# A change to a kernel

A Trainium2 kernel in raw Bass. Each change is traced through the code before it is run; then its result is given, and at the end why.

## The inputs

From the reference program:

~~~python
D_MODEL = 2048
BATCH = 1
SEQ = 256
DEPTH = 1
CHUNK = 64
Q_BLOCK = 128
N_MIXERS = 3
RMS_EPS = 1e-6
SB_HEADS = 16
SB_HEAD_DIM = D_MODEL // SB_HEADS
HG_HEADS = 16
HG_KEY_DIM = D_MODEL // HG_HEADS
HG_VAL_DIM = D_MODEL // HG_HEADS
HG_WIDTH = HG_HEADS * HG_KEY_DIM
MLA_HEADS = 16
MLA_NOPE = 128
MLA_ROPE = 64
MLA_V = 128
MLA_Q_RANK = 768
MLA_KV_RANK = 512
ROPE_THETA = 10000.0
D_FF = 4 * D_MODEL
LEFT_CHUNKS = 8
BAND = LEFT_CHUNKS + 1
MIX_WIDTH = D_MODEL
ATTN_WIDTH = MIX_WIDTH // 2
POOL_WIDTH = MIX_WIDTH - ATTN_WIDTH
HEAD_DIM = 128
N_HEADS = ATTN_WIDTH // HEAD_DIM
REL_CLIP = 128
POOL_WINDOWS = (2, 4, 8, 16)
N_POOL_GROUPS = len(POOL_WINDOWS)
POOL_GROUP = POOL_WIDTH // N_POOL_GROUPS
IN_WIDTH = 3 * ATTN_WIDTH + POOL_WIDTH
D_FF_2 = 5632
CONV_WIDTH = 3
NORM_EPS = 1e-6
_drawn_inputs = setup_inputs
def setup_inputs(seed=0):
    out = dict(first_inputs(seed))
    for name, value in second_inputs(seed + 1).items():
        if name != "x":
            out[name + "_2"] = value
    return out
def setup_inputs(seed=0):
    import zlib
    import numpy as np
    out = dict(_drawn_inputs(seed))
    spreads = {}
    factors = {'norm_mix': 3.372,
     'norm_mlp': 2.848,
     'pre_mix_g_2': 3.315,
     'rel_bias_2': 4.647,
     'pool_scale_2': 3.78,
     'post_mix_g_2': 3.456,
     'pre_ffn_g_2': 3.311,
     'conv_b_2': 6.974,
     'post_ffn_g_2': 4.804}
    for name, (base, spread) in spreads.items():
        noise = np.random.default_rng([zlib.crc32(name.encode()), seed]).standard_normal(out[name].shape)
        drawn = base * np.exp(spread * noise) if base else spread * noise
        out[name] = __import__('jax').numpy.asarray(drawn.astype(out[name].dtype))
    for name, factor in factors.items():
        out[name] = (out[name] * factor).astype(out[name].dtype)
    return out
~~~

## The kernel

This version passes the check below. Parts that the changes do not touch are left out, as marked.

~~~python
import concourse.bass as bass
from concourse import mybir
from contextlib import ExitStack
F32 = mybir.dt.float32
F32R = mybir.dt.float32r
ALU = mybir.AluOpType
ACT = mybir.ActivationFunctionType
KT = 16
TOK = 256
STRIP = 512
NRAW = 6
NW = 5
LEAD = NW - 1
EPS = 1e-6
QSCALE = 128.0 ** -0.5
WINDOWS = (2, 4, 8, 16)
class Queue:
    def __init__(self, name, sem):
        self.name, self.sem, self.count, self.items, self.met = name, sem, 0, [], {}
    def waits(self, tokens):
        for sem, value in tokens:
            if self.met.get(sem.name, 0) < value:
                self.met[sem.name] = value
                self.items.append(lambda eng, s=sem, v=value: eng.wait_ge(s, v))
    def op(self, fn, *tokens):
        self.waits(tokens)
        self.count += 1
        self.items.append(lambda eng: fn(eng).then_inc(self.sem, 1))
        return (self.sem, self.count)
    def dma(self, out, in_, sem, total, *tokens):
        self.waits(tokens)
        self.items.append(lambda eng: eng.dma_start(out, in_).then_inc(sem, 16))
        return (sem, total)
# ... lines 34 to 36 left out
def build(nc, A, out):
    with ExitStack() as ctx:
        def sb(name, shape, dt=F32):
            return ctx.enter_context(nc.sbuf_tensor(name, shape, dt))
        def sem(name):
            return ctx.enter_context(nc.semaphore(name))
        xT = sb("xT", [128, KT, TOK])
        QK = sb("QK", [128, 4096])
        raw = sb("raw", [128, NRAW * 1024])
        Wh = sb("Wh", [128, NW, 1024], F32R)
        Wl = sb("Wl", [128, NW, 1024], F32R)
        T0 = sb("T0", [128, 4, TOK])
        T1 = sb("T1", [128, 4, TOK])
        zs = sb("zs", [128, 1536])
        E = sb("E", [128, 1536])
# ... lines 52 to 62 stand in the diff
        def area(*specs):
            with ExitStack() as phase:
                return [phase.enter_context(nc.sbuf_tensor(n, sh, dt)) for n, sh, dt in specs]
        def attention_area(n):
# ... lines 67 to 73 stand in the diff
        A2, vb2, oHL2 = attention_area(2)
        hid2, = area(("hid2", [128, 24, 2 * TOK], F32R))
        xn = QK[:, :].rearrange("p (t n) -> p t n", t=2)
        qk = QK[:, :].rearrange("p (g w h q) -> p g w h q", g=2, w=2, h=4)
        mT = QK[:, :].rearrange("p (t q) -> p t q", t=KT)
        Bt = vb2[:, :].rearrange("p (h k) -> p h k", h=8)
        vbv = {n: v[:, :].rearrange("p (j t n) -> p j t n", j=2, t=2) for n, v in ((1, vb1), (2, vb2))}
        rawv = raw[:, :].rearrange("p (s n) -> p s n", s=NRAW)
        stage = raw[:, 0:4096].rearrange("p (t n) -> p t n", t=2)
        Z3 = zs[:, :].rearrange("p (h q) -> p h q", h=4)
        E3 = E[:, :].rearrange("p (h q) -> p h q", h=4)
        Z4 = zs[:, 0:1024].rearrange("p (t q) -> p t q", t=4)
        E4 = E[:, 0:1024].rearrange("p (t q) -> p t q", t=4)
        PE = Queue("pe", sem("s_pe"))
        AC = Queue("act", sem("s_act"))
        DV = Queue("dve", sem("s_dve"))
        PO = Queue("pool", sem("s_pool"))
# ... lines 91 to 97 stand in the diff
            return q.op(lambda e: e.tensor_tensor(o, a, b, op), *w)
        def stt(o, a, s, b, op0, op1, w=()):
            return DV.op(lambda e: e.scalar_tensor_tensor(out=o, in0=a, scalar=s, in1=b, op0=op0, op1=op1), *w)
        def ts(o, a, s1, s2, op0, op1=None, w=()):
            if op1 is None:
                return DV.op(lambda e: e.tensor_scalar(o, a, s1, None, op0), *w)
            return DV.op(lambda e: e.tensor_scalar(o, a, s1, s2, op0, op1), *w)
        def mm(e, o, l, r, start, stop):
            return e.matmul(o, l, r, start=start, stop=stop, skip_group_check=True)
        def rows4(r):
            return r[:, :].unsqueeze(1).broadcast_to([128, 4, TOK])
        free = {n: [] for n in ("T0", "T1", "E", "zs", "set0", "set1", "mT", "qk0", "qk1")}
# ... lines 110 to 113 left out
        def side_set():
            return 1 - now[0], free[f"set{1 - now[0]}"]
        c_id0 = PO.op(lambda e: e.memset(ident[:, :], 0.0))
        c_tr0 = PO.op(lambda e: e.memset(tri[:, :], 1.0))
        c_one = PO.op(lambda e: e.memset(ones[:, :], 1.0))
        c_ident = PO.op(lambda e: e.affine_select(out=ident[:, :], in_=ident[:, :], compare_op=ALU.not_equal, fill=1.0,
                                                  base=0, pattern=[[-1, 128]], channel_multiplier=1), c_id0)
        c_tri = PO.op(lambda e: e.affine_select(out=tri[:, :], in_=tri[:, :], compare_op=ALU.is_ge, fill=0.0,
                                                base=0, pattern=[[-1, 128]], channel_multiplier=1), c_tr0)
        V = T1[:, :, :].rearrange("p t q -> p (t q)")
        vec = V[:, 0:640].rearrange("p (j n) -> p j n", j=5)
        x_in = A["x"]
        tx = [[SP.dma(xn[:, t, c * 1024:(c + 1) * 1024], x_in[0, t * 128:(t + 1) * 128, c * 1024:(c + 1) * 1024],
                      s_x[2 * c + t], 16) for t in range(2)] for c in range(2)]
# ... lines 128 to 134 stand in the diff
            SP.dma(vec[row:row + src.shape[0], 0, :], src, s_vec, 0)
            row += src.shape[0]
        SP.dma(vec[0:88, 1:4, :], A["conv_w_2"][0].rearrange("j (t p) -> t j p", p=128), s_vec, 0)
        SP.dma(vec[0:88, 4, :], A["conv_b_2"].rearrange("o (t p) -> (o t) p", p=128), s_vec, 0)
# ... lines 139 to 146 stand in the diff
            def f(e):
                for j in range(8):
                    for t in range(2):
                        r = tp(e, ps[s][:, j // 2, (j % 2) * 256 + t * 128:(j % 2) * 256 + t * 128 + 128],
                               xn[:, t, (half * 8 + j) * 128:(half * 8 + j + 1) * 128])
                return r
            k = PE.op(f, *w, *tx[half], c_ident)
            for c in range(2):
                a = half * 8 + 4 * c
                t = DV.op(lambda e, a=a, c=c: e.tensor_copy(xT[:, a:a + 4, :].rearrange("p t q -> p (t q)"),
                                                  ps[s][:, 2 * c:2 * c + 2, :].rearrange("p b n -> p (b n)")), k)
                t_xT[a:a + 4] = [t] * 4
            free[f"set{s}"] = [t]
# ... lines 160 to 219 stand in the diff
                t_aHL[j] = split_tile(aHL[:, j, :], xT[:, j, :], G["mix"][:, j:j + 1], [t_xT[j], t_g])
        pieces = []
        def strip(w, col, ks, mov, tok, evac, kind="T", koff=0):
            for n, kp in enumerate(ks):
                src = w[kp * 256:(kp + 1) * 256, col:col + STRIP].rearrange("(t p) n -> p t n", p=128)
                pieces.append(dict(src=src, shape=2, mov=mov, kt=2 * (kp - koff), tok=tok, kind=kind, first=n == 0,
                                   last=n == len(ks) - 1, evac=evac))
# ... lines 227 to 234 stand in the diff
            dst = T1[:, :, :] if dst is None else dst
            a = act(T0[:, :, :], ps[s][:, :, TOK:2 * TOK], w=[k, *free["T0"]])
            b = tt(DV, dst, ps[s][:, :, 0:TOK], T0[:, :, :], ALU.add, w=[a, k, *w])
            free["T0"], free[f"set{s}"] = [b], [b]
            return b
        def add_to(dst, s, k, w=()):
            a = tt(DV, dst, dst, ps[s][:, :, TOK:2 * TOK], ALU.add, w=[k, *w])
            b = tt(DV, dst, dst, ps[s][:, :, 0:TOK], ALU.add, w=[a])
            free[f"set{s}"] = [b]
            return b
        def split_block(dst, src, w, wd=()):
# ... lines 246 to 248 left out
        t_oHL = [None] * KT
        q_t, k_t, v_t, s_t, a_t = {}, {}, {}, {}, {}
        vfree, afree = {0: [], 1: []}, {0: [], 1: []}
        def evac_qk(which, g, scale, r, rtok):
            def f(s, k):
                b = common(s, k, w=free["T1"])
                c = stt(qk[:, g % 2, which, :, :], T1[:, :, :], scale, rows4(r), ALU.mult, ALU.mult,
                        w=[b, state[rtok], *free[f"qk{g % 2}"]])
                free["T1"] = [c]
                (k_t if which else q_t)[g] = c
            return f
        def evac_v(g, blk):
# ... lines 261 to 267 stand in the diff
        def keep_past(buf, w):
            for b in (0, 2):
                v = buf[:, :, b * 128:(b + 1) * 128]
                x = PO.op(lambda e, v=v: e.affine_select(out=v, in_=v, compare_op=ALU.is_gt, fill=0.0, base=0,
                                                         pattern=[[0, 4], [1, 128]], channel_multiplier=-1), *w)
# ... lines 273 to 277 left out
                def m(e):
                    for h in range(4):
                        mm(e, ps[s][:, h, 0:256], kk[:, h, 0:128], q[:, h, :], True, True)
                        r = mm(e, ps[s][:, h, 256:384], kk[:, h, 128:256], q[:, h, 128:256], True, True)
                    return r
# ... lines 283 to 292 left out
        def sb_weights(g):
            def f():
                s, w = side_set()
                dst = A1[:, g % 2, :, :]
                def m(e):
                    for h in range(4):
                        mm(e, ps[s][:, h, 0:256], tri[:, :], E3[:, h, 0:256], True, False)
                        mm(e, ps[s][:, h, 128:256], ones[:, :], E3[:, h, 256:384], False, True)
                        r = mm(e, ps[s][:, h, 256:384], tri[:, :], E3[:, h, 256:384], True, True)
                    return r
                k = PE.op(m, s_t[g], c_tri, c_one, *w)
                free["E"] = [k]
                d = tt(DV, dst, Z3, ps[s][:, :, 0:384], ALU.subtract, w=[k, *afree[g % 2]])
                free[f"set{s}"], free["zs"] = [d], [d]
                d = act(dst, dst, ACT.Exp, w=[d])
                a_t[g] = keep_past(dst, [d])
            return f
        def values(g, blk):
            def f():
                s, w = side_set()
                A_, v, oHL = (A1, vbv[1], oHL1) if blk == 1 else (A2, vbv[2], oHL2)
                def m(e):
                    for h in range(4):
                        c = slice(h * 128, (h + 1) * 128)
                        mm(e, ps[s][:, h, 0:256], v[:, g % 2, 0, c], A_[:, g % 2, h, 0:256], True, False)
                        r = mm(e, ps[s][:, h, 128:256], v[:, g % 2, 1, c], A_[:, g % 2, h, 256:384], False, True)
                    return r
                k = PE.op(m, v_t[g], a_t[g], *w)
                vfree[g % 2], afree[g % 2] = [k], [k]
                hi = act(oHL[:, 4 * g:4 * g + 4, 0:TOK], ps[s][:, :, 0:TOK], w=[k])
                lo = tt(DV, oHL[:, 4 * g:4 * g + 4, TOK:2 * TOK], ps[s][:, :, 0:TOK],
                        oHL[:, 4 * g:4 * g + 4, 0:TOK].bitcast(F32), ALU.subtract, w=[hi, k])
                free[f"set{s}"] = [hi, lo]
                t_oHL[4 * g:4 * g + 4] = [[hi, lo]] * 4
            return f
        ALL8 = list(range(8))
        w_qkv = A["sb_w_qkv"][0]
        first = {}
        for g in range(4):
            for which, name in enumerate("qk"):
                first[name, g] = strip(w_qkv, which * 2048 + g * STRIP, ALL8, aHL, t_aHL,
                                       evac_qk(which, g, 1.0 if which else QSCALE, r_a, "r1"))
            first["v", g] = strip(w_qkv, 4096 + g * STRIP, ALL8, aHL, t_aHL, evac_v(g, 1), kind="N")
# ... lines 336 to 346 stand in the diff
            after(first["v", g] + 1, sb_scores(g))
            after(first["v", g] + 6, sb_weights(g))
            after((first["q", g + 1] if g < 3 else first["o"]) + 2, values(g, 1))
        def evac_residual(s4, gain=None):
            def f(s, k):
                x4 = xT[:, 4 * s4:4 * s4 + 4, :]
                b = add_to(x4, s, k)
                if gain is None:
                    return
                def tiles(a):
# ... lines 357 to 363 stand in the diff
            return f
        for s4 in range(4):
            strip(A["sb_w_o"][0], s4 * STRIP, ALL8, oHL1, t_oHL, evac_residual(s4, "mlp"))
        t_hid = [None] * 24
        def evac_relu(t0):
            def f(s, k):
                b = common(s, k, w=free["T1"])
                c = stt(T1[:, :, :], T1[:, :, :], 0.0, rows4(r_b), ALU.max, ALU.mult, w=[b, state["r2"]])
                d = act(T0[:, :, :], T1[:, :, :], ACT.Square, w=[c, *free["T0"]])
                t = split_block(hid1[:, t0:t0 + 4, :], T0[:, :, :], [d, k])
                free["T0"], free["T1"] = t, [d]
                t_hid[t0:t0 + 4] = [t] * 4
            return f
        def load_bias(s, k):
            src = bass.AP(tensor=A["rel_rows"].tensor, offset=1, ap=[[1, 128], [385, 8], [1, 256]])
# ... lines 379 to 384 left out
            def m(e):
                for j in range(4):
                    r = mm(e, ps[s][:, j, :], tri[:, :], vb2[:, j * 512:(j + 1) * 512], True, True)
                return r
# ... lines 389 to 393 left out
        at = 0
        for c, n in enumerate((6, 5, 5)):
# ... lines 396 to 399 left out
            for s4 in range(4):
                ev = evac_residual(s4, "in2" if c == 2 else None)
                if c == 2 and s4 == 3:
                    ev = (lambda ev: lambda s, k: (ev(s, k), load_bias(s, k)))(ev)
                strip(w2, s4 * STRIP, list(range(2 * at, 2 * (at + n))), hid1, t_hid, ev, koff=2 * at)
            at += n
        def norm_x(q):
            def f():
                for j in range(4 * q, 4 * q + 4):
# ... lines 409 to 415 stand in the diff
        def evac_pool(u):
            def f(s, k):
                b = common(s, k, w=free["T1"])
                un, bufs = E4, [T1, T0]
                def windows():
                    c = tt(PO, un, T1[:, :, :], rows4(r_b), ALU.mult, w=[b, state["r4"], *free["E"]])
                    w0, src = [c, *free["T0"]], un
                    for i in range(2 * u + 2):
                        sh = 1 << i
                        a = 2 if i == 2 * u + 1 else 0
                        dst = bufs[i % 2]
                        x = tt(PO, dst[:, a:4, sh:TOK], src[:, a:4, sh:TOK], src[:, a:4, 0:TOK - sh], ALU.add, w=w0)
                        y = PO.op(lambda e, dst=dst, src=src, a=a, sh=sh: e.tensor_copy(dst[:, a:4, 0:sh], src[:, a:4, 0:sh]), *w0)
                        w0, src = [x, y], dst
                    free["T0"], free["T1"], free["E"] = w0, w0, w0
                    later(2 if u == 0 else 5, lambda: means(w0))
                def means(w0):
                    t = []
                    for j in range(2):
                        g = 2 * u + j
                        tiles = slice(2 * j, 2 * j + 2)
                        B = bufs[g % 2]
# ... lines 438 to 442 left out
                    last = []
# ... lines 444 to 452 left out
            def f(s, k):
                b = common(s, k, w=free["T1"])
                free["T1"] = []
                for m in range(4):
                    n = 4 * j + m
                    t_oHL[8 + n] = split_tile(oHL2[:, 8 + n, :], T1[:, m, :], G["pool"][:, n:n + 1], [b])
                    free["T1"] = free["T1"] + t_oHL[8 + n]
            return f
        w_in = A["w_in_2"][0]
        first2 = {}
        u0 = strip(w_in, 3072, ALL8, aHL, t_aHL, evac_pool(0))
        strip(w_in, 3072 + STRIP, ALL8, aHL, t_aHL, evac_pool(1))
        for g in range(2):
            first2["q", g] = strip(w_in, g * STRIP, ALL8, aHL, t_aHL, evac_qk(0, g, QSCALE, r_b, "r4"))
            if g == 0:
                for j in range(2):
                    src = A["pool_w_2"][0][2 * j:2 * j + 2].rearrange("g (t p) n -> p (g t) n", p=128)
                    pieces.append(dict(src=src, shape=4, mov=oHL2, kt=4 * j, tok=t_pool, kind="P", first=True, last=True,
                                       evac=evac_mix(j)))
# ... lines 472 to 479 left out
        def sm_scores(g):
            def f():
# ... lines 482 to 484 left out
                def m(e):
                    for h in range(4):
                        mm(e, ps[s][:, h, 0:128], q[:, h, 0:128], kk[:, h, 0:128], True, True)
                        r = mm(e, ps[s][:, h, 128:384], q[:, h, 128:256], kk[:, h, :], True, True)
                    return r
                k = PE.op(m, q_t[g], k_t[g], *w)
                free[f"qk{g % 2}"] = [k]
                b0 = tt(DV, Z3[:, :, 0:128], ps[s][:, :, 0:128], B4[:, :, 128:256], ALU.add, w=[k, state["bias"], *free["zs"]])
# ... lines 493 to 518 left out
        def sm_turn(g):
            def f():
                s, w = side_set()
                def m(e):
                    for h in range(4):
                        for b in range(3):
                            r = tp(e, ps[s][:, h, b * 128:(b + 1) * 128], Z3[:, h, b * 128:(b + 1) * 128])
                    return r
                k = PE.op(m, *s_t[g], c_ident, *w)
                free["zs"] = [k]
                a_t[g] = act(A2[:, g % 2, :, :], ps[s][:, :, 0:384], w=[k])
                free[f"set{s}"] = [a_t[g]]
            return f
        for g in range(2):
# ... lines 533 to 579 stand in the diff
                C, name = (E4, "E") if which else (Z4, "zs")
                n0 = which * 44 + 4 * j
                def scaled():
                    u = tt(PO, T1[:, :, :], T1[:, :, :], rows4(r_b), ALU.mult, w=[b, state["r6"]])
                    free["T1"] = [u]
                    later(1, lambda: newest(u))
# ... lines 586 to 593 left out
                last = []
# ... lines 595 to 601 left out
                def gated(c):
                    if not which:
                        state["gelu"] = act(Z4, Z4, ACT.Gelu_apprx_tanh, w=[c])
                        return
                    g = tt(PO, E4, E4, Z4, ALU.mult, w=[c, state["gelu"]])
                    free["zs"] = [g]
                    def halves():
                        t = split_block(hid2[:, t0:t0 + 4, :], E4, [g, k])
# ... lines 610 to 653 stand in the diff
                s, w = side_set()
                def m(e):
                    for t in range(2):
                        for j in range(8):
                            r = tp(e, ps[s][:, 2 * t + j // 4, (j % 4) * 128:(j % 4 + 1) * 128],
                                   xT[:, 8 * c + j, t * 128:(t + 1) * 128])
                    return r
                k = PE.op(m, *w)
                for t in range(2):
                    x = act(x3n[:, t, c * 1024:(c + 1) * 1024], ps[s][:, 2 * t:2 * t + 2, :].rearrange("p b n -> p (b n)"), w=[k])
# ... lines 664 to 669 stand in the diff
            for j in range(n):
                for which in range(2):
                    i = strip(wu, which * 5632 + (at + j) * STRIP, ALL8, aHL, t_aHL, evac_conv(at + j, which, 4 * j))
# ... lines 673 to 682 stand in the diff
        def load(i):
            if i < N:
                p = pieces[i]
                dst = rawv[:, i % NRAW, :].rearrange("p (t n) -> p t n", t=p["shape"])
                w = [t_lo[i - NRAW]] if i >= NRAW else []
                t_load[i] = SP.dma(dst, p["src"], s_raw[i % NRAW], 16 * (i // NRAW + 1), *w)
        def split(i):
            if i < N:
                w = [t_load[i]] + ([t_pe[i - NW]] if i >= NW else [])
                t_hi[i] = act(Wh[:, i % NW, :], rawv[:, i % NRAW, :], w=w)
                t_lo[i] = tt(DV, Wl[:, i % NW, :], rawv[:, i % NRAW, :], Wh[:, i % NW, :].bitcast(F32), ALU.subtract,
                             w=[t_hi[i], *w])
                load(i + NRAW)
# ... lines 696 to 701 stand in the diff
                        x = mov[:, kt + t, :]
                        for m in range(4):
                            c = slice(t * 512 + m * 128, t * 512 + (m + 1) * 128)
# ... lines 705 to 719 stand in the diff
                            for t in range(2):
                                c = slice((2 * g + t) * 256 + m * 128, (2 * g + t) * 256 + (m + 1) * 128)
                                x = mov[:, kt + 2 * g + t, :]
                                mm(e, P[:, 2 * g + m, :], wh[:, c], x, t == 0, False)
                                r = mm(e, P[:, 2 * g + m, 0:TOK], wl[:, c], x[:, 0:TOK], False, t == 1)
# ... lines 725 to 731 stand in the diff
        split(0)
        turn_x(1)
        first_tiles(4, 8)
        split(1)
        first_tiles(8, 12)
        split(2)
        first_tiles(12, KT)
        split(3)
        for g, win in enumerate(WINDOWS):
            DV.op(lambda e, g=g, win=win: e.memset(ic16[:, g, :], 1.0 / win))
            t_ms = (DV.sem, DV.count)
            for t in range(win - 1):
                t_ic = DV.op(lambda e, g=g, t=t: e.memset(ic16[:, g, t:t + 1], 1.0 / (t + 1)), t_ms)
        cur = None
        for i in range(N):
            p = pieces[i]
            place[0] = i
            split(i + LEAD)
# ... lines 750 to 772 stand in the diff
        @block.sync
        def _(eng):
            SP.replay(eng)
        @block.scalar
        def _(eng):
            AC.replay(eng)
        @block.vector
        def _(eng):
            DV.replay(eng)
        @block.gpsimd
        def _(eng):
            PO.replay(eng)
        @block.tensor
        def _(eng):
# ... lines 787 to 790 left out
def kernel(**inputs):
# ... lines 792 to 797 left out
    rows = _np.asarray(inputs["rel_bias_2"])[0, :, ::-1]
# ... lines 799 to 807 left out
~~~

## The check

Each version is built for the chip and then run in the instruction-level simulator with its race detector on. The run must end, and the outputs must be finite and agree with the reference within bounds. A version can fail by a data race, a semaphore race, a deadlock, NaN or inf, wrong values, a read of memory that it has not written, or a refusal by the build. The simulator fills memory that was never written with NaN and refuses most reads of bytes that still belong to an earlier tile.

## Change 1, to the kernel above

~~~diff
--- before.py
+++ after.py
@@ -52,11 +52,11 @@
         ident = sb("ident", [128, 128])
         tri = sb("tri", [128, 128])
         ones = sb("ones", [128, 128])
-        gains = sb("gains", [128, 136])
+        gains = sb("gains", [128, 120])
         conv = sb("conv", [128, 4, 88])
         r_a = sb("r_a", [128, TOK])
         r_b = sb("r_b", [128, TOK])
-        rs = sb("rs", [128, 12])
+        rs = sb("rs", [128, 24])
         small = sb("small", [128, 16])
         ic16 = sb("ic16", [128, 4, 16])
         ps = [ctx.enter_context(nc.psum_tensor(f"ps{i}", [128, 4, 512], F32)) for i in range(2)]
@@ -67,7 +67,7 @@
             return area((f"A{n}", [128, 2, 4, 384], F32), (f"vb{n}", [128, 4096 // 2], F32),
                         (f"oHL{n}", [128, KT, 2 * TOK], F32R))
         aHL, = area(("aHL", [128, KT, 2 * TOK], F32R))
-        x3n, yn = area(("x3n", [128, 2, 2048], F32), ("yn", [128, 2, 2048], F32))
+        x3n, g_row = area(("x3n", [128, 2, 2048], F32), ("g_row", [128, 2048], F32))
         sb("front", [128, 8192])
         A1, vb1, oHL1 = attention_area(1)
         hid1, = area(("hid1", [128, 24, 2 * TOK], F32R))
@@ -91,7 +91,7 @@
         SP = Queue("sp", None)
         s_raw = [sem(f"s_raw{i}") for i in range(NRAW)]
         s_x = [sem(f"s_x{i}") for i in range(4)]
-        s_vec, s_bt, s_out = sem("s_vec"), sem("s_bt"), sem("s_out")
+        s_vec, s_bt, s_gr, s_out = sem("s_vec"), sem("s_bt"), sem("s_gr"), sem("s_out")
         def act(o, i, f=ACT.Copy, w=(), **kw):
             return AC.op(lambda e: e.activation(o, i, f, **kw), *w)
         def tt(q, o, a, b, op, w=()):
@@ -128,7 +128,7 @@
         row = 0
         vec_loads = 0
         for name in ("norm_mix", "norm_mlp", "final_norm", "pre_mix_g_2", "post_mix_g_2", "pre_ffn_g_2",
-                     "post_ffn_g_2", "pool_scale_2"):
+                     "pool_scale_2"):
             a = A[name]
             src = a.rearrange("(t p) -> t p", p=128) if len(a.shape) == 1 else a.rearrange("o (t p) -> (o t) p", p=128)
             vec_loads += 1
@@ -139,8 +139,8 @@
         t_vec = (s_vec, 16 * (vec_loads + 2))
         def tp(e, o, i, n=128):
             return e.transpose(o, i, ident[0:n, 0:n])
-        G = {n: gains[:, 16 * j:16 * j + 16] for j, n in enumerate(("mix", "mlp", "final", "pre2", "post2", "ffn", "pffn"))}
-        G["pool"], G["in2"] = gains[:, 112:120], gains[:, 120:136]
+        G = {n: gains[:, 16 * j:16 * j + 16] for j, n in enumerate(("mix", "mlp", "final", "pre2", "post2", "ffn"))}
+        G["pool"], G["in2"] = gains[:, 96:104], gains[:, 104:120]
         t_xT = [None] * KT
         def turn_x(half):
             s, w = next_set()
@@ -160,60 +160,74 @@
         turn_x(0)
         s, w = next_set()
         def f(e, s=s):
-            tp(e, ps[s][:, 0, 0:120], vec[0:120, 0, :], 120)
+            tp(e, ps[s][:, 0, 0:104], vec[0:104, 0, :], 104)
             for j in range(4):
                 r = tp(e, ps[s][:, 1, j * 88:(j + 1) * 88], vec[0:88, 1 + j, :], 88)
             return r
         k = PE.op(f, t_vec, c_ident)
-        t_g = DV.op(lambda e, s=s: e.tensor_copy(gains[:, 0:120], ps[s][:, 0, 0:120]), k)
+        t_g = DV.op(lambda e, s=s: e.tensor_copy(gains[:, 0:104], ps[s][:, 0, 0:104]), k)
         t_cv = DV.op(lambda e, s=s: e.tensor_copy(conv[:, :, :].rearrange("p j n -> p (j n)"), ps[s][:, 1, 0:352]), k)
-        t_gG = DV.op(lambda e: e.tensor_tensor(gains[:, 120:136], gains[:, 32:48], gains[:, 48:64], ALU.mult), t_g)
+        t_gG = DV.op(lambda e: e.tensor_tensor(gains[:, 104:120], gains[:, 32:48], gains[:, 48:64], ALU.mult), t_g)
         free[f"set{s}"], free["T1"] = [t_cv], [k]
         t_aHL = [None] * KT
         def split_tile(dst, src, gain, w, wd=()):
             h = act(dst[:, 0:TOK], src, w=w, scale=gain)
             l = stt(dst[:, TOK:2 * TOK], src, gain, dst[:, 0:TOK].bitcast(F32), ALU.mult, ALU.subtract, w=[h, *w, *wd])
             return [h, l]
-        def squares(strip, src, w, q=None, odd=None):
-            q = q or PO
+        def squares(strip, src, w, odd=None):
             name, B = (odd or ("T1", T1)) if strip % 2 else ("E", E4)
             a = act(B[:, :, :], src, ACT.Square, w=[*w, *free[name]])
-            b = tt(q, B[:, 0:2, :], B[:, 0:2, :], B[:, 2:4, :], ALU.add, w=[a])
-            c = tt(q, Z4[:, strip, :], B[:, 0, :], B[:, 1, :], ALU.add, w=[b, *free["zs"]])
+            b = tt(PO, B[:, 0:2, :], B[:, 0:2, :], B[:, 2:4, :], ALU.add, w=[a])
+            if strip == 0:
+                c = tt(PO, Z4[:, 0, :], B[:, 0, :], B[:, 1, :], ALU.add, w=[b, *free["zs"]])
+            else:
+                b = tt(PO, B[:, 0, :], B[:, 0, :], B[:, 1, :], ALU.add, w=[b])
+                c = tt(PO, Z4[:, 0, :], Z4[:, 0, :], B[:, 0, :], ALU.add, w=[b, state["sum"]])
             free[name] = [c]
-            state["squared"] = a
-            return c
+            state["sum"] = c
         rc_a, rc_b = rs[:, 8:10], rs[:, 10:12]
-        def rms(parts, col, row=None, times=None):
-            s, fr = side_set()
-            def f(e):
-                for t in range(2):
-                    for j in range(4):
-                        r = mm(e, ps[s][:, 0, t:t + 1], Z4[:, j, t * 128:(t + 1) * 128], ones[:, 0:1], j == 0, j == 3)
-                return r
-            k = PE.op(f, *parts, *fr, c_one)
-            free["zs"] = [k]
-            mean, root, y, h = (rs[:, 2 * j:2 * j + 2] for j in range(4))
-            v = ts(mean, ps[s][:, 0, 0:2], 1.0 / 2048, EPS, ALU.mult, ALU.add, w=[k])
-            p = act(root, mean, ACT.Sqrt, w=[v])
-            a = DV.op(lambda e: e.reciprocal(y, root), p)
+        row_sums = rs[:, 12:20].rearrange("p (t j) -> p t j", t=2)
+        def root(col, total, w, times=None, meanwhile=None):
+            mean, r, y, h = (rs[:, 2 * j:2 * j + 2] for j in range(4))
+            v = ts(mean, total, 1.0 / 2048, EPS, ALU.mult, ALU.add, w=w)
+            p = act(r, mean, ACT.Sqrt, w=[v])
+            if meanwhile:
+                meanwhile()
+            a = DV.op(lambda e: e.reciprocal(y, r), p)
             a = tt(DV, h, y, y, ALU.mult, w=[a])
             a = tt(DV, h, h, mean, ALU.mult, w=[a])
             a = ts(h, h, -0.5, 1.5, ALU.mult, ALU.add, w=[a])
             a = tt(DV, col, y, h, ALU.mult, w=[a])
-            free[f"set{s}"] = [v]
             if times is not None:
                 a = tt(DV, col, col, times, ALU.mult, w=[a])
-            if row is None:
-                return a, None
-            D = E[:, 0:TOK]
+            return v, a
+        def rms(col, times=None):
+            s, fr = side_set()
+            def f(e):
+                for t in range(2):
+                    r = mm(e, ps[s][:, 0, t:t + 1], Z4[:, 0, t * 128:(t + 1) * 128], ones[:, 0:1], True, True)
+                return r
+            k = PE.op(f, state["sum"], *fr, c_one)
+            free["zs"] = [k]
+            v, a = root(col, ps[s][:, 0, 0:2], [k], times)
+            free[f"set{s}"] = [v]
+            return a
+        def diagonal(col, a):
+            D = zs[:, 512:512 + TOK]
             for t in range(2):
-                d = ts(D[:, t * 128:(t + 1) * 128], ident[:, :], col[:, t:t + 1], None, ALU.mult, w=[a, c_ident, *free["E"]])
-            k = PE.op(lambda e: mm(e, ps[s][:, 1, 0:TOK], ones[:, :], D, True, True), d, v)
-            x = act(row[:, :], ps[s][:, 1, 0:TOK], w=[k])
-            free[f"set{s}"], free["E"] = [x], [k]
-            return a, x
-        parts = [None] * 4
+                d = ts(D[:, t * 128:(t + 1) * 128], ident[:, :], col[:, t:t + 1], None, ALU.mult, w=[a, c_ident, *free["zs"]])
+            return D, d
+        def spread(col, a, row):
+            D, d = diagonal(col, a)
+            def turned():
+                s, fr = side_set()
+                k = PE.op(lambda e: mm(e, ps[s][:, 1, 0:TOK], ones[:, :], D, True, True), d, *fr)
+                x = act(row[:, :], ps[s][:, 1, 0:TOK], w=[k])
+                free[f"set{s}"], free["zs"] = [x], [k]
+                return x
+            return turned
+        def ready_sqrt():
+            act(rs[:, 20:21], ones[:, 0:1], ACT.Sqrt, w=[c_one])
         state = {}
         def first_tiles(a, b):
             for j in range(a, b):
@@ -227,8 +241,9 @@
             return len(pieces) - len(ks)
         jobs = {}
         place = [0]
-        def after(i, job):
-            jobs.setdefault(i, []).append(job)
+        def after(i, job, ahead=False):
+            at = jobs.setdefault(i, [])
+            at.insert(0 if ahead else len(at), job)
         def later(n, job):
             after(place[0] + n, job)
         def common(s, k, dst=None, w=()):
@@ -261,7 +276,7 @@
             def f(s, k):
                 col, tok = (rc_a, state["r1c"]) if blk == 1 else (rc_b, state["r4c"])
                 for t in range(2):
-                    a = act(vbv[blk][:, g % 2, t, :], ps[s][:, t, :], w=[k, tok, *vfree[g % 2]], scale=col[:, t:t + 1])
+                    a = act(vbv[blk][:, g % 2, t, :], ps[s][:, t, :], w=[k[t], tok, *vfree[g % 2]], scale=col[:, t:t + 1])
                 free[f"set{s}"] = [a]
                 v_t[g] = a
             return f
@@ -336,11 +351,15 @@
         first["o"] = len(pieces)
         def r_job(name, col, row, times=None):
             def f():
-                state[name + "c"], state[name] = rms(parts, col, row, times)
+                state[name + "c"] = rms(col, times)
+                turned = spread(col, state[name + "c"], row)
+                def g():
+                    state[name] = turned()
+                after(place[0] + 1, g, ahead=True)
             return f
         for j in range(4):
             def first_squares(j=j):
-                parts[j] = squares(j, xT[:, 4 * j:4 * j + 4, :], [t_xT[4 * j]])
+                squares(j, xT[:, 4 * j:4 * j + 4, :], [t_xT[4 * j]])
             after(j, first_squares)
         after(5, r_job("r1", rc_a, r_a))
         for g in range(4):
@@ -357,7 +376,7 @@
                     for j in (a, a + 1):
                         t_aHL[j] = split_tile(aHL[:, j, :], xT[:, j, :], G[gain][:, j:j + 1], [b, k])
                 def sums():
-                    parts[s4] = squares(s4, x4, [b])
+                    squares(s4, x4, [b])
                 later(0 if s4 == 3 else 1, sums)
                 later(1, lambda: tiles(4 * s4))
                 later(2, lambda: tiles(4 * s4 + 2))
@@ -409,7 +428,7 @@
                     t = stt(xT[:, j, :], xT[:, j, :], G["final"][:, j:j + 1], r_a[:, :], ALU.mult, ALU.mult,
                             w=[state["r3"], *t_aHL[j]])
                 def sums():
-                    parts[q] = squares(q, xT[:, 4 * q:4 * q + 4, :], [t], odd=("mT", mT[:, 0:4, :]))
+                    squares(q, xT[:, 4 * q:4 * q + 4, :], [t], odd=("mT", mT[:, 0:4, :]))
                 later(1, sums)
             return f
         t_pool = [None] * 8
@@ -533,47 +552,62 @@
             after(first2["v", g] + 1, sm_scores(g))
             after(first2["v", g] + 6, sm_turn(g))
             after((first2["q", 1] if g == 0 else first2["o"]) + 2, values(g, 2))
+        JUNK = T0[:, :, :].rearrange("p t q -> p (t q)")
+        def square_rows(t, j, src, w):
+            o = JUNK[:, t * 512:(t + 1) * 512]
+            x = act(o, src, ACT.Square, w=[*w, *free["T0"]], accum_out=row_sums[:, t, j:j + 1])
+            free["T0"] = [x]
+            return x
+        def row_total(w):
+            total = rs[:, 22:24]
+            return total, DV.op(lambda e: e.tensor_reduce(total, row_sums, mybir.AxisListType.X, ALU.add), *w)
         def evac_mixed(s4):
             def f(s, k):
-                dst = mT[:, 4 * s4:4 * s4 + 4, :]
-                b = common(s, k, dst=dst, w=[k])
+                cs = slice(s4 * STRIP, (s4 + 1) * STRIP)
+                q = [square_rows(t, s4, ps[s][:, t, :], [k[t]]) for t in range(2)]
+                c = []
+                def copy(t):
+                    c.append(DV.op(lambda e: e.tensor_copy(xn[:, t, cs], ps[s][:, t, :]), q[t]))
+                copy(0)
                 if s4 < 3:
-                    def sums():
-                        parts[s4] = squares(s4, dst, [b])
-                    later(1, sums)
+                    copy(1)
+                    free[f"set{s}"] = c
                     return
-                parts[s4] = squares(s4, dst, [b], DV)
-                _, state["r5"] = rms(parts, rc_a, r_a)
-                def begin(a, n):
-                    t = [stt(mT[:, j, :], mT[:, j, :], G["post2"][:, j:j + 1], r_a[:, :], ALU.mult, ALU.mult, w=[state["r5"]])
-                         for j in range(a, a + n)]
-                    t = [tt(PO, xT[:, j, :], xT[:, j, :], mT[:, j, :], ALU.add, w=[t[j - a]]) for j in range(a, a + n)]
-                    return [(j, t[j - a], act(aHL[:, j, 0:TOK], xT[:, j, :], w=[t[j - a], k], scale=G["ffn"][:, j:j + 1]))
-                            for j in range(a, a + n)]
-                def end(begun):
-                    for j, t, h in begun:
+                total, a = row_total(q)
+                _, a = root(rc_a, total, [a], meanwhile=lambda: copy(1))
+                D, d = diagonal(rc_a, a)
+                def turn(j, b):
+                    def m(e):
+                        for i in range(2):
+                            for t in range(2):
+                                r = mm(e, ps[s][:, b, i * 256 + t * 128:i * 256 + (t + 1) * 128],
+                                       xn[:, t, (j + i) * 128:(j + i + 1) * 128], D[:, t * 128:(t + 1) * 128], True, True)
+                        return r
+                    return PE.op(m, d, *bank_free[b // 2])
+                def tiles(j0):
+                    b0 = j0 // 2 % 4
+                    ks = [turn(j0 + i, b0 + i // 2) for i in (0, 2)]
+                    ht = []
+                    for i in range(4):
+                        j, b = j0 + i, b0 + i // 2
+                        t = stt(xT[:, j, :], ps[s][:, b, i % 2 * 256:i % 2 * 256 + 256], G["post2"][:, j:j + 1], xT[:, j, :],
+                                ALU.mult, ALU.add, w=[ks[i // 2]])
+                        ht.append((j, t, act(aHL[:, j, 0:TOK], xT[:, j, :], w=[t], scale=G["ffn"][:, j:j + 1])))
+                    bank_free[b0 // 2] = [t]
+                    free[f"set{s}"], free["zs"] = [t], [ks[1]]
+                    for j, t, h in ht:
                         lo = stt(aHL[:, j, TOK:2 * TOK], xT[:, j, :], G["ffn"][:, j:j + 1], aHL[:, j, 0:TOK].bitcast(F32),
                                  ALU.mult, ALU.subtract, w=[t, h])
                         t_aHL[j] = [h, lo]
-                        if j % 4 == 3:
-                            def sums(j=j, t=t):
-                                parts[j // 4] = squares(j // 4, xT[:, j - 3:j + 1, :], [t])
-                            later(2, sums)
-                def step(a, begun):
-                    def g():
-                        end(begun)
-                        if a < KT:
-                            later(1, step(a + 2, begin(a, 2)))
-                    return g
-                done = begin(0, 4)
-                end(done[0:2])
-                for n in (4, 6, 8):
-                    done = done[2:] + begin(n, 2)
-                    end(done[0:2])
-                later(0, step(10, done[2:]))
+                    later(2, lambda: squares(j0 // 4, xT[:, j0:j0 + 4, :], [t]))
+                bank_free = [c, c]
+                tiles(0)
+                for n in (1, 2, 3):
+                    later(n, lambda n=n: tiles(4 * n))
             return f
         for s4 in range(4):
-            strip(A["w_o_2"][0], s4 * STRIP, [4, 5, 6, 7, 0, 1, 2, 3], oHL2, t_oHL, evac_mixed(s4))
+            strip(A["w_o_2"][0], s4 * STRIP, [4, 5, 6, 7, 0, 1, 2, 3], oHL2, t_oHL, evac_mixed(s4), kind="N")
+        after(first2["o"] + 16, ready_sqrt)
         def evac_conv(j, which, t0):
             def f(s, k):
                 b = common(s, k, w=free["T1"])
@@ -610,44 +644,28 @@
                         free["E"] = t
                         t_hid[t0:t0 + 4] = [t] * 4
                     later(1, halves)
-                later(0 if "r6" in state else 1, scaled)
-            return f
-        def turn_y(s4, s, w):
-            def m(e):
-                for t in range(2):
-                    for j in range(4):
-                        r = tp(e, ps[s][:, t, j * 128:(j + 1) * 128], mT[:, 4 * s4 + j, t * 128:(t + 1) * 128])
-                return r
-            return PE.op(m, *w)
+                later(0 if "r6" in state else 2, scaled)
+            return f
         def evac_y(c, s4):
             def f(s, k):
-                dst = mT[:, 4 * s4:4 * s4 + 4, :]
+                cs = slice(s4 * STRIP, (s4 + 1) * STRIP)
                 if c == 0:
-                    common(s, k, dst=dst, w=[k])
+                    for t in range(2):
+                        y = DV.op(lambda e, t=t: e.tensor_copy(xn[:, t, cs], ps[s][:, t, :]), k[t])
+                    free[f"set{s}"] = [y]
                     return
-                b = add_to(dst, s, k)
-                def sums():
-                    parts[s4] = squares(s4, dst, [b], DV if s4 == 3 else PO)
-                def gain():
-                    for j in range(4 * s4, 4 * s4 + 4):
-                        x = act(mT[:, j, :], mT[:, j, :], w=[b, state["squared"]], scale=G["pffn"][:, j:j + 1])
-                    return x
-                def turned(x):
-                    s, w = side_set()
-                    k = turn_y(s4, s, [x, *w])
-                    for t in range(2):
-                        x = act(yn[:, t, s4 * 512:(s4 + 1) * 512], ps[s][:, t, :], w=[k])
-                    free[f"set{s}"] = [x]
-                    state["yn"] = x
+                y = [tt(DV, xn[:, t, cs], xn[:, t, cs], ps[s][:, t, :], ALU.add, w=[k[t]]) for t in range(2)]
+                free[f"set{s}"] = [y[1]]
+                q = [square_rows(t, s4, xn[:, t, cs], [y[t]]) for t in range(2)]
+                def gained(t, engine, o):
+                    return tt(engine, o, xn[:, t, cs], g_row[:, cs], ALU.mult, w=[y[t], q[t], state["g_row"]])
                 if s4 < 3:
-                    later(1, sums)
-                    later(2, lambda: later(1, lambda x=gain(): turned(x)))
+                    state["yg"] = [gained(t, PO, xn[:, t, cs]) for t in range(2)]
                     return
-                sums()
-                x = gain()
-                state["r7c"], _ = rms(parts, rc_a)
-                state["y3"] = turn_y(3, s, [x, *free[f"set{s}"]])
-                state["y3set"] = s
+                g = [gained(0, DV, xn[:, 0, cs])]
+                total, a = row_total(q)
+                _, state["r7c"] = root(rc_a, total, [a], meanwhile=lambda: g.append(gained(1, DV, xn[:, 1, cs])))
+                state["yg"] += g
             return f
         def turn_x3(c):
             def f():
@@ -664,6 +682,9 @@
                 free[f"set{s}"] = [x]
                 state["x3n"] = x
             return f
+        def gain_rows():
+            src = bass.AP(tensor=A["post_ffn_g_2"].tensor, offset=0, ap=[[0, 128], [1, 2048]])
+            state["g_row"] = AC.dma(g_row[:, :], src, s_gr, 16, t_pe[place[0]])
         wu, wd = A["w_up_2"][0], A["w_down_2"][0]
         at = 0
         for c, n in enumerate((6, 5)):
@@ -673,10 +694,12 @@
                     if at + j + which == 0:
                         after(i + 8, r_job("r6", rc_b, r_b))
             for s4 in range(4):
-                i = strip(wd, s4 * STRIP, list(range(2 * at, 2 * (at + n))), hid2, t_hid, evac_y(c, s4), koff=2 * at)
+                i = strip(wd, s4 * STRIP, list(range(2 * at, 2 * (at + n))), hid2, t_hid, evac_y(c, s4), kind="N", koff=2 * at)
                 if c == 1 and s4 == 0:
+                    after(i + 1, gain_rows)
                     after(i + 6, turn_x3(0))
                     after(i + 8, turn_x3(1))
+                    after(i + 12, ready_sqrt)
             at += n
         N = len(pieces)
         t_load, t_hi, t_lo, t_pe = {}, {}, {}, {}
@@ -696,6 +719,17 @@
         def products(i, s, p):
             wh, wl, mov = Wh[:, i % NW, :], Wl[:, i % NW, :], p["mov"]
             P, kt = ps[s], p["kt"]
+            def rows(q):
+                def f(e):
+                    for t in range(2):
+                        c = slice(t * 512, (t + 1) * 512)
+                        hi = mov[:, kt + t, q * 128:(q + 1) * 128]
+                        lo = mov[:, kt + t, TOK + q * 128:TOK + (q + 1) * 128]
+                        mm(e, P[:, q, :], hi, wh[:, c], p["first"] and t == 0, False)
+                        mm(e, P[:, q, :], hi, wl[:, c], False, False)
+                        r = mm(e, P[:, q, :], lo, wh[:, c], False, p["last"] and t == 1)
+                    return r
+                return f
             def f(e):
                 if p["kind"] == "T":
                     for t in range(2):
@@ -705,15 +739,6 @@
                             end = p["last"] and t == 1
                             mm(e, P[:, m, :], wh[:, c], x, p["first"] and t == 0, False)
                             r = mm(e, P[:, m, 0:TOK], wl[:, c], x[:, 0:TOK], False, end)
-                elif p["kind"] == "N":
-                    for t in range(2):
-                        c = slice(t * 512, (t + 1) * 512)
-                        for q in range(2):
-                            hi = mov[:, kt + t, q * 128:(q + 1) * 128]
-                            lo = mov[:, kt + t, TOK + q * 128:TOK + (q + 1) * 128]
-                            mm(e, P[:, q, :], hi, wh[:, c], p["first"] and t == 0, False)
-                            mm(e, P[:, q, :], hi, wl[:, c], False, False)
-                            r = mm(e, P[:, q, :], lo, wh[:, c], False, p["last"] and t == 1)
                 else:
                     for g in range(2):
                         for m in range(2):
@@ -725,7 +750,7 @@
                 return r
             n = p["shape"]
             w = [t_hi[i], t_lo[i]] + [t for j in range(kt, kt + n) for t in p["tok"][j]]
-            return f, w
+            return [rows(0), rows(1)] if p["kind"] == "N" else [f], w
         for i in range(NRAW):
             load(i)
         first_tiles(0, 4)
@@ -750,23 +775,27 @@
             w = []
             if p["first"]:
                 cur, w = next_set()
-            f, wp = products(i, cur, p)
-            t_pe[i] = PE.op(f, *w, *wp)
+            fs, wp = products(i, cur, p)
+            k = [PE.op(f, *w, *wp) for f in fs]
+            t_pe[i] = k[-1]
             if p["last"]:
-                p["evac"](cur, t_pe[i])
+                p["evac"](cur, k if p["kind"] == "N" else t_pe[i])
             for job in jobs.pop(i, ()):
                 job()
         for i in sorted(jobs):
             for job in jobs[i]:
                 job()
         n_out = 0
-        s = state["y3set"]
-        for t in range(2):
-            for c, y, w in ((slice(0, 1536), yn[:, t, 0:1536], state["yn"]), (slice(1536, 2048), ps[s][:, t, :], state["y3"])):
-                d = stt(stage[:, t, c], y, rc_a[:, t:t + 1], x3n[:, t, c], ALU.mult, ALU.add,
-                        w=[state["r7c"], w, state["x3n"], t_lo[N - 1]])
-                q = AC if n_out % 2 else SP
-                q.dma(out[0, t * 128:(t + 1) * 128, c], stage[:, t, c], s_out, 0, d)
+        wait = [state["r7c"], *state["yg"], state["x3n"], t_lo[N - 1]]
+        for c in range(4):
+            for t in range(2):
+                cs, r = slice(c * 512, (c + 1) * 512), rc_a[:, t:t + 1]
+                if c == 1:
+                    d = act(stage[:, t, cs], xn[:, t, cs], w=wait, scale=r)
+                    d = tt(PO, stage[:, t, cs], stage[:, t, cs], x3n[:, t, cs], ALU.add, w=[d])
+                else:
+                    d = stt(stage[:, t, cs], xn[:, t, cs], r, x3n[:, t, cs], ALU.mult, ALU.add, w=wait)
+                SP.dma(out[0, t * 128:(t + 1) * 128, cs], stage[:, t, cs], s_out, 0, d)
                 n_out += 1
         SP.waits([(s_out, 16 * n_out)])
         block = ctx.enter_context(nc.Block())
~~~

### Trace

1. Hunks in diff order.
- `gains` goes from 136 to 120 columns and `rs` from 12 to 24.
- `yn` (16 KiB) becomes `g_row` (8 KiB) beside `x3n`. Semaphore `s_gr` is new.
- `post_ffn_g_2` leaves the vec loads. The `G` slices, the vec transpose and `t_gG` shift to match.
- `squares` keeps one running sum in `Z4[:,0,:]`. `rms` is split into `root`, `rms`, `diagonal` and `spread`, with D in zs columns 512:768. `ready_sqrt` is new.
- `after` gains `ahead`. `evac_v` waits on `k[t]`. `r_job` finishes one place later.
- `square_rows`, `row_total` and a new `evac_mixed` use `xn`, T0, banks 0-3 and kind "N".
- The conv delay goes from 1 to 2. `evac_y` works in token rows. `gain_rows` is a DMA on the ACT queue.
- N products become two PE ops. The output stage is rewritten.

2. Gains. Six 16-row vectors plus 8 pool rows give 104, so `vec[0:104, 0, :]` is covered by the loads. pool = 96:104 and in2 = 104:120 = final (32:48) × pre2 (48:64). `vec_loads` is 7 and `t_vec` is 16·9, matching nine DMAs. rs columns: 0-7 scratch, 8-11 rc, 12-19 row_sums, 20 dummy, 22-23 total. None overlap. Net space: −64 B for gains and +48 B for rs; the overlaid area shrinks.

3. `squares`. Strip 0 writes `Z4[:,0,:]` after `free["zs"]`. Strips 1-3 fold B into B[:,0], then add with waits on `b` and `state["sum"]`. The printed calls come in order 0,1,2,3, among them those at places 0..3 at the start, and at P+2..P+5 after the mixer, where P is its last piece. The PE read waits on the last sum. It closes.

4. `rms`: two N=1 matmuls into columns 0 and 1 of bank 0, both with start. Does the second start harm column 0? The Trainium skill's PSUM page says that start clears bits, not data, and nothing accumulates afterwards. `ts` reads after k, and the set is released with v.

5. `spread` builds D now, but the matmul is recorded one place later, and meanwhile `free["zs"]` names only the rms matmul. Could another writer of zs get in between?
- For r1 the places are 5 and 6; the first scores come at `first["v", 0] + 1` = 17.
- For r6 the job is at i+8 = P+9 and `turned` is at P+10, put first by `ahead=True`. The first conv evacuation is at P+8, so `scaled` is at P+10, behind `turned`, and `state["r6"]` exists.
- The placements of r2, r3 and r4 are in left-out lines, so those gaps cannot be counted.
The printed cases close. r1 is set at place 6 and first needed in the evacuation at 7.

6. N products. Each piece makes `rows(0)` on bank 0 and `rows(1)` on bank 1. start is set only for the first piece at t=0, one accumulation per bank. The second op's waits are already met. `t_pe[i] = k[-1]`, so reuse of a weight slot waits for both. `evac_v` on bank 0 may run while PE writes bank 1; the skill's PSUM page allows different banks. The final ACT read of bank 1 releases the set, and ACT is a strict FIFO.

7. `evac_mixed`, strips 0-2. ACT squares bank t after `k[t]` into T0 columns t·512, guarded by `free["T0"]`. The DVE copy of bank t waits on `q[t]`, so ACT and DVE never share a bank. The set is freed by both copies. The copies write `xn`, which shares QK with qk. The last qk reads are PE scores before these products, and each copy follows q ← k on the in-order PE. Only the accumulator outputs j=0..3 write row_sums, each its own column.

8. Strip 3. `row_total` waits on both q. ACT order covers columns 0-2. `meanwhile` runs copy(1) inside `root`, before `diagonal`, so `c` holds two tokens when `tiles(0)` uses `bank_free = [c, c]`. d is a later DVE op than every copy, so PE sees all of `xn`. The output `ps[s][:, b, i*256+t*128...]` has channels on partitions and tokens along the row, scaled by the diagonal: shapes 128×128 by 128×128. The four starts in one bank cover disjoint columns and nothing accumulates.

9. Bank rotation: j0 = 0, 4, 8, 12 gives b0 = 0, 2, 0, 2. `tiles(8)` waits for the last DVE read of `tiles(0)` through `bank_free[0]`, and `tiles(12)` for that of `tiles(4)`. Products at P+1..P+8 use the other set. Set s is next taken at P+9, after `free` holds the last t. D at zs 512:768 is read through P+3; the sum from P+2 writes only 0:256. The next D waits for a later PE op.

10. Are aHL tiles recorded in time? P+1 needs tiles 0,1 and P+2 needs 2,3, both from `tiles(0)` at P. P+3 needs 4,5, set at P+1. P+5 needs 8,9, set at P+2. P+7 needs 12,13, set at P+3. The overwrite of aHL is ordered by t ← ks, behind all earlier PE reads. The in-place `stt` on xT takes one PSUM input, which is legal. The squares closure sees the fourth tile's t.

11. `evac_y`. Block c=0 copies into `xn` after `k[t]`, far behind the PE turns that read it. Block c=1 adds one PSUM and one SBUF operand, and squares before the gain. `gained` waits on `y[t]`, `q[t]` and `g_row`, so the in-place gain cannot beat ACT's read. The Pool multiply touches SBUF only. Strip 3 uses DVE; both tokens are in `g` before `state["yg"] += g`, since `meanwhile` has run.

12. `g_row` lies over bytes 16-24 KiB of the aHL area. Is aHL still read? `gain_rows` is at i+1 of the last down block's first strip and waits on `t_pe[place[0]]`, after every conv product. Those products had waited for the ACT and DVE splits. x3n takes the first 16 KiB, disjoint. The broadcast source reads 2048 values of DRAM, and a repeated source is allowed. The DMA has its own semaphore with one increment of 16, and the first use is at i+7.

13. Is the residual turn's side set safe at i+8? The strip evacuated at i+7 left `free = [y[1]]`, the last DVE bank read; ACT squares SBUF there. Closed. The two `ready_sqrt` writes to column 20 are separated by long ACT chains through other engines.

14. Output. `wait` has r7c, Pool tokens of strip 2 (later than those of 0 and 1), both DVE gains, x3n and the last `t_lo`. That `t_lo` waited on its `t_hi`, so raw is free for `stage`. For c=1 ACT scales, then Pool adds x3n after `d`, which itself waited on everything. Eight DMAs raise s_out to 128, the value waited on. y·g·r + x3 is the intended result.

15. Engine arguments. `tensor_reduce` takes [128,2,4] to [128,2] along the free axis on DVE. The Trainium skill does not say how the builder orders its arguments. A Square with an accumulator output is an ACT form the skill describes.

16. Weighing: no printed line yields a fault. The riskiest access is the reuse of PSUM banks in `tiles(8)`, closed by `bank_free[b0 // 2] = [t]`. Next is D pending in zs until `turned`, closed for r6 by `ahead=True` and the delay of 2. What remains is the unseen placement of r2 to r4. The forecast is a pass.

Verdict before the run: it passes the check (chance of passing: 83 in 100).

### Result

The version passed the check.

## Why change 1 passed

A near version failed with a data race:

~~~text
PsumBankConflict: PSUM bank conflict (core 0): Activation READ(ps0) and the earlier DVE READ(ps0) both use PSUM bank 0, partitions 0-31, and nothing orders them: the earlier instruction is DVE instruction #766 and engine Activation is only synchronized with DVE instructions through #761.
Prior Instruction I-6837 : DVE TensorCopy wait:S[s_pe]>=543 out=[dt.float32@QK_set:[[4096, 128], [1, 512]]] in=[dt.float32@ps0_set:[[2048, 128], [1, 512]]]  update:S[s_dve]++1
[cut]
~~~

From that version to this one:

~~~diff
--- before.py
+++ after.py
@@ -565,13 +565,15 @@
             def f(s, k):
                 cs = slice(s4 * STRIP, (s4 + 1) * STRIP)
-                q, c = [], []
-                for t in range(2):
-                    q.append(square_rows(t, s4, ps[s][:, t, :], [k[t]]))
-                    c.append(DV.op(lambda e, t=t: e.tensor_copy(xn[:, t, cs], ps[s][:, t, :]), k[t]))
-                free[f"set{s}"] = [*q, *c]
+                q = [square_rows(t, s4, ps[s][:, t, :], [k[t]]) for t in range(2)]
+                c = []
+                def copy(t):
+                    c.append(DV.op(lambda e: e.tensor_copy(xn[:, t, cs], ps[s][:, t, :]), q[t]))
+                copy(0)
                 if s4 < 3:
+                    copy(1)
+                    free[f"set{s}"] = c
                     return
                 total, a = row_total(q)
-                v, a = root(rc_a, total, [a])
+                _, a = root(rc_a, total, [a], meanwhile=lambda: copy(1))
                 D, d = diagonal(rc_a, a)
                 def turn(j, b):
@@ -599,5 +601,5 @@
                         t_aHL[j] = [h, lo]
                     later(2, lambda: squares(j0 // 4, xT[:, j0:j0 + 4, :], [t]))
-                bank_free = [[*q, *c], [*q, *c]]
+                bank_free = [c, c]
                 tiles(0)
                 for n in (1, 2, 3):
~~~

The easiest place to break is the new `evac_mixed`, where ACT and DVE both read the same product bank: `square_rows(t, s4, ps[s][:, t, :], [k[t]])` on ACT and the `tensor_copy` of `ps[s][:, t, :]` on DVE. The copy waits on `q[t]`, the token of that bank's square, so the two reads never overlap. `q[t]` itself follows `k[t]`, and `free[f"set{s}"] = c` is enough afterwards because each copy already implies its square.

In the near version the copy waited only on `k[t]`, and the square on `k[t]` and `free["T0"]`, so neither waited on the other. Its message names a DVE TensorCopy waiting only for `S[s_pe]>=543`, reading ps0 and writing `QK_set` in runs of 512, against an Activation read of ps0 in bank 0, partitions 0-31. That fits the row copy into `xn`. The ACT instruction is not printed; it is likely the square of the same bank.

The deciding rule is that two engines may not access one PSUM bank and quadrant at once, read against read included. The message applies it, and the Trainium skill's PSUM page states it from measurements. The code supplies the missing order. The message reports one conflict; whether the near version held others is not shown.

On a chip. No chip run of this version is shown, and a pass in the simulator leaves that open.

The trace in hindsight. The forecast was right. Step 7 decided it: the copy waits on `q[t]`, "so ACT and DVE never share a bank". Step 12 is false in "the first use is at i+7", and step 13 in "the strip evacuated at i+7": the second down block has n=5 and thus 10 pieces per strip, so the evacuation is at i+9. At i+8 the side set was last released by `turn_x3(0)` at i+6. Step 2's "the overlaid area shrinks" is false: `sb("front", [128, 8192])` still reserves 32 KiB. The pass settles, for the simulator, step 5's left-out placements of r2 to r4 and step 15's unverified argument order of `tensor_reduce`.

To carry over. When a change makes ACT and DVE both read one PSUM bank, check that one reader waits on the other's token and not only on the matmul, since two reads also collide.
